# A change to a kernel

A Trainium2 kernel in Tile for eight cores. Each change is traced through the code before it is run; then its result is given, and at the end why.

## The inputs

From the reference program:

~~~python
D_MODEL = 1024
BATCH = 1
SEQ = 512
DEPTH = 2
CHUNK = 64
Q_BLOCK = 128
HEAD_DIM = 64
FOX_HEADS = 4
SB_HEADS = 4
SWA_HEADS = 8
SWA_KV_HEADS = 1
SWA_GROUP = SWA_HEADS // SWA_KV_HEADS
SWA_WINDOW = 128
WINDOW_CHUNKS = SWA_WINDOW // CHUNK
D_MIX = (FOX_HEADS + SB_HEADS + SWA_HEADS) * HEAD_DIM
FOX_W = FOX_HEADS * HEAD_DIM
SB_W = SB_HEADS * HEAD_DIM
SWA_W = SWA_HEADS * HEAD_DIM
SWA_KV_W = SWA_KV_HEADS * HEAD_DIM
IN_SPLITS = (FOX_W, FOX_W, FOX_W, FOX_HEADS, SB_W, SB_W, SB_W, SWA_W, SWA_KV_W, SWA_KV_W)
IN_COLS = sum(IN_SPLITS)
D_FF = 4 * D_MODEL
NUM_BUCKETS = 32
MAX_DISTANCE = 128
EPS = 1e-6
kernel_name = "hymba_style_fox_stickbreak_swa_sink_block"
_drawn_inputs = setup_float32
def setup_float32(seed: int = 0) -> dict:
    key = jax.random.key(0)
    ks = jax.random.split(key, 16)
    f32 = jnp.float32
    def gain(k, shape):
        return 1.0 + 0.02 * jax.random.normal(k, shape, f32)
    return {
        "x": jax.random.normal(ks[0], (BATCH, SEQ, D_MODEL), f32),
        "attn_norm_g": gain(ks[1], (DEPTH, D_MODEL)),
        "w_in": jax.random.normal(ks[2], (DEPTH, D_MODEL, IN_COLS), f32) * D_MODEL ** -0.5,
        "b_forget": jax.random.uniform(ks[3], (DEPTH, FOX_HEADS), f32, minval=1.0, maxval=4.0),
        "fox_q_norm_g": gain(ks[4], (DEPTH, HEAD_DIM)),
        "fox_k_norm_g": gain(ks[5], (DEPTH, HEAD_DIM)),
        "swa_q_norm_g": gain(ks[6], (DEPTH, HEAD_DIM)),
        "swa_k_norm_g": gain(ks[7], (DEPTH, HEAD_DIM)),
        "swa_sinks": 0.5 * jax.random.normal(ks[8], (DEPTH, SWA_HEADS), f32),
        "rel_bias": 0.5 * jax.random.normal(ks[9], (NUM_BUCKETS, SWA_HEADS), f32),
        "group_norm_g": gain(ks[10], (DEPTH, D_MIX)),
        "w_out": jax.random.normal(ks[11], (DEPTH, D_MIX, D_MODEL), f32) * D_MIX ** -0.5,
        "mlp_norm_g": gain(ks[12], (DEPTH, D_MODEL)),
        "w_up": jax.random.normal(ks[13], (DEPTH, D_MODEL, D_FF), f32) * D_MODEL ** -0.5,
        "w_down": jax.random.normal(ks[14], (DEPTH, D_FF, D_MODEL), f32) * D_FF ** -0.5,
    }
def setup_float32(seed=0):
    import zlib
    import numpy as np
    out = dict(_drawn_inputs(seed))
    spreads = {}
    factors = {'fox_q_norm_g': 8.0,
     'fox_k_norm_g': 7.959,
     'swa_q_norm_g': 5.359,
     'swa_k_norm_g': 5.168,
     'swa_sinks': 64.0,
     'group_norm_g': 3.053,
     'mlp_norm_g': 2.999}
    for name, (base, spread) in spreads.items():
        noise = np.random.default_rng([zlib.crc32(name.encode()), seed]).standard_normal(out[name].shape)
        drawn = base * np.exp(spread * noise) if base else spread * noise
        out[name] = jnp.asarray(drawn.astype(out[name].dtype))
    for name, factor in factors.items():
        out[name] = (out[name] * factor).astype(out[name].dtype)
    return out
def setup_inputs():
    return {k: jnp.asarray(v).astype(jnp.bfloat16) for k, v in setup_float32(0).items()}
~~~

## The kernel

This version passes the check below. Lines that stand in the diff are not repeated here, as marked.

~~~python
import math
import numpy as np
import ml_dtypes
import concourse.bass as bass
from concourse import mybir
AF = mybir.ActivationFunctionType
ALU = mybir.AluOpType
AX = mybir.AxisListType
BF = mybir.dt.bfloat16
HF = mybir.dt.float16
F32 = mybir.dt.float32
GROUPS = [list(range(8))]
NEG = -1e30
EPS = 1e-6
L = 2
def input_shard_spec():
    ax = ("core_a", "core_b", "hbm")
    return {"w_up": (None, None, ax), "w_down": (None, ax, None)}
def _bucket(rel):
    half, max_exact = 16, 8
    side = np.where(rel > 0, half, 0)
    n = np.abs(rel)
    n_large = np.maximum(n, max_exact).astype(np.float32)
    large = max_exact + (
        np.log(n_large / np.float32(max_exact)).astype(np.float32)
        / np.float32(math.log(128 / max_exact))
        * np.float32(half - max_exact)
    ).astype(np.int32)
    large = np.minimum(large, half - 1)
    return side + np.where(n < max_exact, n, large)
def _consts():
    p = np.arange(128)[:, None]
    f = np.arange(128)[None, :]
    c = {}
    c["ident"] = (p == f) * 1.0
    c["mean"] = np.full((128, 128), 1 / 1024)
    c["anti"] = (p + f == 127) * 1.0
    c["masku"] = np.where(f > p, NEG, 0.0)
    c["maskt"] = np.where(p > f, NEG, 0.0)
    c["masks"] = np.where(p >= f, NEG, 0.0)
# ... lines 41 to 85 stand in the diff
        tc.sbuf_pool(name="sb", bufs=1) as sb,
        tc.sbuf_pool(name="wk", bufs=1) as wk,
        tc.sbuf_pool(name="bigp", bufs=4) as bigp,
        tc.psum_pool(name="ps", bufs=8) as pp,
    ):
        nc.scalar.preload_act_table_set("natural_log_exp_and_others")
        def ps(name, dt=F32):
            n = 512 if dt == F32 else 1024
            return pp.tile([128, n], dt, tag="b", name=name)
        def big8(name, shape):
            t = bigp.tile([128, 4096], HF, tag="big8", name=name)
            a = t[0:shape[0], :]
            if len(shape) == 3:
                return a.rearrange("p (a b) -> p a b", a=shape[1])
            return a.rearrange("p (a b c) -> p a b c", a=shape[1], b=shape[2])
        mm = nc.tensor.matmul
        act = nc.scalar.activation
# ... lines 103 to 111 stand in the diff
        G1 = sb.tile([32, 128], BF, name="grow1")
        G2 = sb.tile([4, 128], BF, name="grow2")
        sk = sb.tile([128, 2, 2], BF, name="sk")
        W = [sb.tile([128, 8, 385], BF, name=f"w_in{l}") for l in range(L)]
        WO = [sb.tile([128, 8, 1024], BF, name=f"w_o{l}") for l in range(L)]
        WU = [sb.tile([128, 8, 512], BF, name=f"w_u{l}") for l in range(L)]
        WD = [sb.tile([128, 4, 1024], BF, name=f"w_d{l}") for l in range(L)]
        base = pid * 64 + is_sb * 516
        hd4 = pid % 4
        def load_w_in(l):
            src = ins["w_in"][l]
            r = []
            for dst, off, n in (
                (0, base, 64), (64, pid * 64 + 1540, 64), (128, base + 256, 64),
                (192, 2052, 128), (320, base + 512, 64), (384, hd4 + 768, 1),
            ):
                sl = src[:, bass.ds(off, n)] if not isinstance(off, int) else src[:, off:off + n]
                r.append(nc.sync.dma_start(out=W[l][:, :, dst:dst + n], in_=sl.rearrange("(k p) c -> p k c", p=128)))
            return r
        nc.sync.dma_start(out=xo[:], in_=ins["x"][0, bass.ds(pid * 64, 64), :])
        nc.scalar.dma_start(out=G[0:16, :], in_=ins["attn_norm_g"].rearrange("l (c p) -> (l c) p", p=128))
        nc.sync.dma_start(out=cb[:, 0:256], in_=cbig_d[:, 0:256])
# ... lines 134 to 140 stand in the diff
        for i, nm in enumerate(("swa_q_norm_g", "swa_k_norm_g")):
            nc.sync.dma_start(out=G2[2 * i:2 + 2 * i, 64:128], in_=ins[nm][:, :])
        nc.sync.dma_start(out=cb[:, 256:], in_=cbig_d[:, 256:])
        for l in range(L):
            nc.sync.dma_start(out=sk[:, 0, l:l + 1], in_=ins["swa_sinks"][l, bass.ds(pid, 1)].partition_broadcast(128))
            nc.sync.dma_start(out=sk[:, 1, l:l + 1], in_=ins["b_forget"][l, bass.ds(hd4, 1)].partition_broadcast(128))
        nc.scalar.dma_start(out=G1[0:16, :], in_=ins["mlp_norm_g"].rearrange("l (c p) -> (l c) p", p=128))
        for l in range(L):
            nc.scalar.dma_start(
                out=G1[16 + 8 * l:24 + 8 * l, :].rearrange("r (t p) -> r t p", t=2),
                in_=ins["group_norm_g"][l].rearrange("(t r p) -> r t p", t=2, p=64))
        def after(dmas, ins_):
            for d in dmas:
                tc.add_manual_dep(d.ins, ins_.ins.name, mybir.DependencyInfo(
                    mybir.DependencyClass.Sync, mybir.DependencyReason.DATA), reason="load order")
        def load_wo(l):
            return [nc.sync.dma_start(
                out=WO[l][64 * h:64 * h + 64, 4 * q:4 * q + 4, :],
                in_=ins["w_out"][l, 512 * h + 256 * q:512 * h + 256 * q + 256, :].rearrange("(r p) c -> p r c", p=64))
                for q in range(2) for h in range(2)]
        def load_mlp(l):
            r = []
            for q in range(2):
                r.append(nc.sync.dma_start(out=WU[l][:, 4 * q:4 * q + 4, :], in_=ins["w_up"][l, 512 * q:512 * q + 512, :].rearrange("(k p) f -> p k f", p=128)))
            for q in range(2):
                r.append(nc.sync.dma_start(out=WD[l][:, 2 * q:2 * q + 2, :], in_=ins["w_down"][l, 256 * q:256 * q + 256, :].rearrange("(k p) f -> p k f", p=128)))
            return r
        def cst(k):
            o, n = offs[k]
            return cb[:, o:o + n]
        ident, anti, ones, cpre = cst("ident"), cst("anti"), cst("ones"), cst("cpre")
        eps_t = sb.tile([128, 1], F32, name="eps_t")
        nc.vector.memset(eps_t[:], EPS)
        epsc = eps_t[:, 0:1]
        onef = sb.tile([1, 1], F32, name="onef")
        nc.vector.memset(onef[:], 1.0)
        def mean_sq(x, name):
            xsq = wk.tile([128, 8, 64], BF, name="xsq")
# ... lines 179 to 186 stand in the diff
            al = sb.tile([128, 64], F32, name="al" + name)
# ... lines 188 to 197 stand in the diff
                stt(dst[:, c, :], x[:, c, :], gcol[:, gidx + c:gidx + c + 1], al[:], ALU.mult, ALU.mult)
        xres = sb.tile([128, 8, 64], F32, name="xres")
        gcol = sb.tile([128, 48], F32, name="gcol")
        pt = ps("pxo", BF)
        for c in range(8):
            nc.tensor.transpose(pt[:, 64 * c:64 * c + 64], xo[:, 128 * c:128 * c + 128], ident[0:64, 0:64])
        nc.vector.tensor_copy(xres[:].rearrange("p c f -> p (c f)"), pt[:, 0:512])
        pg = ps("pg", BF)
        nc.tensor.transpose(pg[:, 0:16], G[0:16, :], ident[0:16, 0:16])
        nc.vector.tensor_copy(gcol[:, 0:16], pg[:, 0:16])
# ... lines 208 to 214 stand in the diff
                s = slice(2 * p, 2 * p + 2)
# ... lines 216 to 314 stand in the diff
            nc.vector.tensor_scalar(f2[:], f1[:], 30.0, None, ALU.min)
            act(f2[:], f2[:], AF.Exp)
            act(f2[:], f2[:], AF.Ln, bias=1.0)
            nlf = wk.tile([128, 4], F32, name="nlf")
            tt(nlf[:], f1[:], f2[:], ALU.max)
            nh = wk.tile([128, 2, 4], BF, name="nh")
# ... lines 321 to 453 stand in the diff
                    oR[:], msg[:].rearrange("p (s f) -> p s f", s=8), remote_sem=cc.sems[0], rearrange="R p S f -> S p R f")
                cc.wait_inc(cc.sems[0], inc, acquire=[oR[:]])
            sq = wk.tile([128, 8, 64], BF, name="sqo")
            act(sq[:], oR[:], AF.Square)
            og = wk.tile([128, 8, 64], HF, name="og")
            tt(og[:], oR[:], bc(gcol[:, 32 + 8 * l:40 + 8 * l].unsqueeze(2), [128, 8, 64]), ALU.mult)
            pgn = ps("pgn")
            for i in range(4):
                mm(pgn[:, 0:128], cst("mfull"), sq[:, i::4, :], start=(i == 0), stop=False, skip_group_check=True)
            for i in range(4):
                mm(pgn[:, 0:64], cst("mswa"), sq[:, 4 + i, :], start=False, stop=False, skip_group_check=True)
                mm(pgn[:, 64:128], cst("mswa"), sq[:, i, :], start=False, stop=(i == 3), skip_group_check=True)
            Tg = wk.tile([128, 2, 64], F32, name="Tg")
            act(Tg[:].rearrange("p a f -> p (a f)"), pgn[:, 0:128], AF.Ln, bias=epsc)
            act(Tg[:], Tg[:], AF.Exp, scale=-0.5)
            mix = wk.tile([128, 2, 4, 64], HF, name="mix")
            tt(mix[:], og[:].rearrange("p (a r) f -> p a r f", a=2), bc(Tg[:].unsqueeze(2), [128, 2, 4, 64]), ALU.mult)
            mixf = mix[:].rearrange("p a r f -> p (a r) f")
            xm = sb.tile([128, 8, 64], F32, name=f"xm{l}")
            xg = sb.tile([128, 8, 64], HF, name=f"xg{l}")
            hM = big8(f"hM{l}", [128, 8, 8, 64])
            with tc.collective(replica_groups=GROUPS, shared_outs=[hM], sems=4) as cc:
                for p in range(4):
                    px = ps("px")
                    for c in (2 * p, 2 * p + 1):
                        for R in range(8):
                            mm(px[:, 64 * (c % 2):64 * (c % 2) + 64], WO[l][:, R, 128 * c:128 * c + 128], mixf[:, R, :],
                               start=(R == 0), stop=(R == 7), skip_group_check=True)
                    s = slice(2 * p, 2 * p + 2)
                    tt(xm[:, s, :], px[:, 0:128].rearrange("p (c f) -> p c f", c=2), xcur[:, s, :], ALU.add)
                    send_rows(xg, xm, 2 * p, 2 * p + 2, 16 + 8 * l, al)
                    inc = cc.remote_dma_broadcast_einops(hM[:, s], xg[:, s, :], remote_sem=cc.sems[p], repeat="R p c f -> S p c R f")
                    cc.wait_inc(cc.sems[p], inc, acquire=[hM[:, s]])
            pSm = mean_sq(xm, f"m{l}")
            lnm, aln = row_scale(pSm, f"m{l}")
            r2 = sb.tile([128, 64], F32, name=f"r2{l}")
            act(r2[:], lnm[:], AF.Exp, scale=-1.0)
            a2 = sb.tile([128, 64], F32, name=f"a2{l}")
            stt(a2[:], al[:], 256.0, al[:], ALU.mult, ALU.mult)
            ia = sb.tile([128, 64], F32, name=f"ia{l}")
# ... lines 494 to 499 stand in the diff
                    mm(pU[f][:], WU[l][:, k, 128 * f:128 * f + 128], hM[:, k], start=(k == 0), stop=(k == 7))
            U = []
            for f in range(4):
                u = wk.tile([128, 512], HF, name=f"u{f}")
                act(u[:], pU[f][:], AF.Relu, scale=1.0 / 16)
                tt(u[:], u[:], u[:], ALU.mult)
                U.append(u)
            D = big8(f"D{l}", [128, 8, 8, 64])
            DR = big8(f"DR{l}", [128, 8, 8, 64])
            xn = sb.tile([128, 8, 64], F32, name=f"xn{l}")
# ... lines 510 to 516 stand in the diff
            else:
                yT = sb.tile([128, 8, 64], BF, name="yT")
                yrow = sb.tile([64, 4, 256], BF, name="yrow")
                yp = [bigp.tile([128, 4096], BF, tag="big8", name=f"yall{p}")[0:64, :].rearrange("p (a b c) -> p a b c", a=2, b=8) for p in range(2)]
                yall = [yp[p // 2][:, p % 2] for p in range(4)]
                shared = [DR] + yp
                nsem = 8
            xs = wk.tile([128, 8, 64], BF, name="xs")
            with tc.collective(replica_groups=GROUPS, shared_outs=shared, sems=nsem) as cc:
                def down(p):
                    s = slice(2 * p, 2 * p + 2)
                    for c in (2 * p, 2 * p + 1):
                        pD = ps("pD")
                        for f in range(4):
                            mm(pD[:], WD[l][:, f, 128 * c:128 * c + 128], U[f][:], start=(f == 0), stop=(f == 3))
                        dst = D[:, c].rearrange("p s f -> p (s f)")
                        if c % 2 == 0:
                            act(dst, pD[:], AF.Copy)
                        else:
                            nc.vector.tensor_copy(dst, pD[:])
                    inc = cc.remote_dma_broadcast_einops(DR[:, s], D[:, s], remote_sem=cc.sems[p], rearrange="R p c S f -> S p c R f")
                    cc.wait_inc(cc.sems[p], inc, acquire=[DR[:, s]])
                def total(p):
                    s = slice(2 * p, 2 * p + 2)
                    pR = ps("pR")
                    for R in range(8):
                        mm(pR[:, 0:128], ident, DR[:, s, R, :], start=(R == 0), stop=(R == 7))
                    t = wk.tile([128, 2, 64], F32, name="t")
                    tt(t[:], pR[:, 0:128].rearrange("p (c f) -> p c f", c=2), bc(r2[:].unsqueeze(1), [128, 2, 64]), ALU.mult)
                    if not last:
                        tt(xn[:, s, :], t[:], xm[:, s, :], ALU.add)
                        send_rows(xgn, xn, 2 * p, 2 * p + 2, 8, al)
                        inc = cc.remote_dma_broadcast_einops(hN[:, s], xgn[:, s, :], remote_sem=cc.sems[4 + p], repeat="R p c f -> S p c R f")
                        cc.wait_inc(cc.sems[4 + p], inc, acquire=[hN[:, s]])
                        act(xs[:, s, :], xn[:, s, :], AF.Square)
                    else:
                        tt(yT[:, s, :], t[:], xm[:, s, :], ALU.add)
                        py = ps("py", BF)
                        for c in range(2):
                            nc.tensor.transpose(py[0:64, 128 * c:128 * c + 128], yT[:, 2 * p + c, :], ident)
                        nc.vector.tensor_copy(yrow[:, p, :], py[0:64, 0:256])
                        inc = cc.remote_dma_broadcast_einops(yall[p], yrow[:, p, :], remote_sem=cc.sems[4 + p], repeat="R p f -> S p R f")
                        cc.wait_inc(cc.sems[4 + p], inc, acquire=[yall[p]])
                down(0)
                down(1)
                down(2)
                total(0)
                down(3)
                total(1)
                total(2)
                total(3)
# ... lines 568 to 576 stand in the diff
                xcur = xn
                _, al = row_scale(pS2, "n")
                sgat = sG
            else:
                for p in range(4):
                    nc.sync.dma_start(
                        out=out[0, :, 256 * p:256 * p + 256].rearrange("(r p) d -> p r d", p=64), in_=yall[p])
~~~

## The check

Each version is built for the chip and then run in the instruction-level simulator with its race detector on. The run must end, and the outputs must be finite and agree with the reference within bounds. A version can fail by a data race, a semaphore race, a deadlock, NaN or inf, wrong values, a read of memory that it has not written, or a refusal by the build. The simulator fills memory that was never written with NaN and refuses most reads of bytes that still belong to an earlier tile. Tile gives a tile its slot at its first write; tiles of one tag take their slots in the order in which the code first writes them, while other ready work may be reordered; a deadlock over slots is found when the kernel is built. The race detector takes semaphore waits and drains, with what follows from them, as order. Queue order serves between TensorE's matmuls and transposes, except in the row-tile case below; on another engine it does not order a compute instruction's write after an earlier compute instruction's read, whatever the distance. It also counts as data races, when nothing orders them, two engines on one PSUM bank and 32-partition quadrant, reads included; two matmuls from different row tiles of one tiling mode into one bank and quadrant; and two Pool instructions in which different Q7 cores both read or both write the same 16 partitions, the cores being counted from each operand's start partition. A wait on an engine's compute instruction covers its earlier compute instructions. Most reads of SBUF or PSUM bytes last written under another tensor's name are refused, padding included.

## Change 1, to the kernel above

~~~diff
--- before.py
+++ after.py
@@ -41,45 +41,43 @@
     c["ntri"] = np.where(p >= f, -1.0, 0.0)
     c["nones"] = -np.ones((128, 128))
     c["ones"] = np.ones((128, 128))
-    c["cpre"] = (np.arange(128)[:, None] <= np.arange(512)[None, :]) * 1.0
+    c["cpre"] = (p <= f) * 1.0
     c["mfull"] = np.where((p < 64) & (f < 64), 1 / 256, np.where((p >= 64) & (f >= 64), 1 / 512, 0.0))
     c["mswa"] = np.where((p >= 64) & (f >= 64), 1 / 512, 0.0)
     rel = np.arange(192) - 127
     b = _bucket(rel)
-    e = np.zeros((128, 384))
+    e = np.zeros((32, 192))
     for i in range(191):
         e[b[i], i] = 1.0
-        e[b[190 - i], 192 + i] = 1.0
     offs, mats, o = {}, [], 0
     for k, v in c.items():
         offs[k] = (o, v.shape[1])
         o += v.shape[1]
         mats.append(v)
     big = np.concatenate(mats, axis=1).astype(ml_dtypes.bfloat16)
-    oneh = e[0:32].astype(ml_dtypes.bfloat16)
-    blk = np.where((p < 64) & (f < 64), 1 / 64, 0.0) + np.where((p >= 64) & (f >= 64), 1 / 64, 0.0)
-    low = np.where((p >= 64) & (f >= 64), 1 / 64, 0.0)
-    mn = np.stack([blk, low]).astype(ml_dtypes.bfloat16)
-    cf = np.zeros((2, 128, 5), np.float32)
-    cf[:, :, 0] = EPS
-    cf[1, :64, 0] = 1.0
-    cf[:, :, 1] = 1.0
-    cf[1, :64, 1] = 0.0
-    cf[:, :, 2] = 1.0 - cf[:, :, 1]
-    cf[:, :, 3] = EPS
-    cf[:, :, 4] = cf[:, :, 0] / 256.0
-    return big, offs, mn, cf, oneh
+    oneh = e.astype(ml_dtypes.bfloat16)
+    cf = np.zeros((2, 128, 2, 6), np.float32)
+    cf[:, :, 0, 0:4] = 1 / 64
+    cf[:, :, 1, 0:4] = EPS
+    cf[:, :, 1, 4:6] = 1.0
+    cf[1, :, 0, 0::2][:, 0:2] = 0.0
+    cf[1, :, 1, 0::2][:, 0:2] = 1.0
+    fl = np.zeros((2, 128, 2), np.float32)
+    fl[:, :, 0] = 1.0
+    fl[1, :64, 0] = 0.0
+    fl[:, :, 1] = 1.0 - fl[:, :, 0]
+    cf = np.concatenate([cf.reshape(2, 128, 12), fl], axis=2)
+    return big, offs, cf, oneh
 def kernel(tc, ins, outs):
     nc = tc.nc
     pid = nc.partition_id()
     is_sb = pid >= 4
     out = outs[0]
-    big, offs, mn_np, cf_np, oneh_np = _consts()
+    big, offs, cf_np, oneh_np = _consts()
     cbig_d = nc.inline_tensor(big, name="cbig")
-    cmn_d = nc.inline_tensor(mn_np, name="cmn")
     cf_d = nc.inline_tensor(cf_np, name="cf")
     oneh_d = nc.inline_tensor(oneh_np, name="oneh")
-    tab_d = nc.dram_tensor("tab", [8, 2, 192], BF, kind="Internal")
+    tab_d = nc.dram_tensor("tab", [8, 192], BF, kind="Internal")
     def bc(ap, shape):
         return ap.to_broadcast(shape)
     with (
@@ -103,9 +101,8 @@
         tt = nc.vector.tensor_tensor
         stt = nc.vector.scalar_tensor_tensor
         cb = sb.tile([128, big.shape[1]], BF, name="cb")
-        cfm = sb.tile([128, 5], F32, name="cfm")
-        oneh = sb.tile([32, 384], BF, name="oneh_s")
-        cmn = sb.tile([128, 128], BF, name="cmn_s")
+        cfm = sb.tile([128, 14], F32, name="cfm")
+        oneh = sb.tile([32, 192], BF, name="oneh_s")
         xo = sb.tile([64, 1024], BF, name="xo")
         rel = sb.tile([32, 8], BF, name="rel")
         G = sb.tile([16, 128], BF, name="grow")
@@ -134,7 +131,6 @@
         nc.scalar.dma_start(out=rel[:], in_=ins["rel_bias"][:, :])
         nc.scalar.dma_start(out=oneh[:], in_=oneh_d[:, :])
         load_w_in(0)
-        nc.sync.dma_start(out=cmn[:], in_=cmn_d[bass.ds(is_sb, 1)].rearrange("a p c -> (a p) c"))
         nc.sync.dma_start(out=cfm[:], in_=cf_d[bass.ds(is_sb, 1)].rearrange("a p c -> (a p) c"))
         for i, nm in enumerate(("fox_q_norm_g", "fox_k_norm_g")):
             nc.sync.dma_start(out=G2[2 * i:2 + 2 * i, 0:64], in_=ins[nm][:, :])
@@ -179,8 +175,13 @@
             act(xsq[:], x[:], AF.Square)
             pS = ps("pS")
             for c in range(8):
-                mm(pS[:, 0:64], cst("mean"), xsq[:, c, :], start=(c == 0), stop=(c == 7))
+                mm(pS[:, 0:64], cst("mean"), xsq[:, c, :], start=(c == 0), stop=(c == 7), skip_group_check=True)
+            mean_col(pS, xsq)
             return pS
+        def mean_col(pS, xsq):
+            for c in range(8):
+                for h in range(2):
+                    mm(pS[64 * h:64 * h + 64, 64:65], xsq[:, c, :], cst("mean")[:, 0:1], start=(c == 0), stop=(c == 7), skip_group_check=True)
         def row_scale(pS, name):
             ln = sb.tile([128, 64], F32, name="ln" + name)
             act(ln[:], pS[:, 0:64], AF.Ln, bias=epsc)
@@ -188,10 +189,15 @@
             act(al[:], ln[:], AF.Exp, scale=-0.5)
             nc.vector.tensor_scalar(al[:], al[:], 1.0, None, ALU.min)
             return ln, al
-        def scaled_ms(pS, al, name):
-            so = sb.tile([128, 64], F32, name="so" + name)
-            stt(so[:], pS[:, 0:64], EPS, al[:], ALU.add, ALU.mult)
-            tt(so[:], so[:], al[:], ALU.mult)
+        def row_col(pS, name):
+            c = sb.tile([128, 1], F32, name="ac" + name)
+            act(c[:], pS[:, 64:65], AF.Ln, bias=epsc)
+            act(c[:], c[:], AF.Exp, scale=-1.0)
+            nc.vector.tensor_scalar(c[:], c[:], 1.0, None, ALU.min)
+            return c
+        def scaled_ms(pS, al2, name):
+            so = sb.tile([128, 1], F32, name="so" + name)
+            stt(so[:], pS[:, 64:65], EPS, al2[:], ALU.add, ALU.mult)
             return so
         def send_rows(dst, x, c0, c1, gidx, al):
             for c in range(c0, c1):
@@ -208,7 +214,7 @@
         pS0 = mean_sq(xres, "x")
         ln0, al = row_scale(pS0, "x")
         hX = big8("hX", [128, 8, 8, 64])
-        sX = sb.tile([128, 8, 64], F32, name="sX")
+        sX = sb.tile([128, 8], F32, name="sX")
         xgX = sb.tile([128, 8, 64], HF, name="xgX")
         with tc.collective(replica_groups=GROUPS, shared_outs=[hX, sX[:]], sems=5) as cc:
             for p in range(4):
@@ -216,99 +222,114 @@
                 send_rows(xgX, xres, 2 * p, 2 * p + 2, 0, al)
                 inc = cc.remote_dma_broadcast_einops(hX[:, s], xgX[:, s, :], remote_sem=cc.sems[p], repeat="R p c f -> S p c R f")
                 cc.wait_inc(cc.sems[p], inc, acquire=[hX[:, s]])
-            so = scaled_ms(pS0, al, "x")
-            inc = cc.remote_dma_broadcast_einops(sX[:], so[:], remote_sem=cc.sems[4], repeat="R p f -> S p R f")
+            so = scaled_ms(pS0, row_col(pS0, "x"), "x")
+            inc = cc.remote_dma_broadcast_einops(sX[:].unsqueeze(2), so[:], remote_sem=cc.sems[4], repeat="R p f -> S p R f")
             cc.wait_inc(cc.sems[4], inc, acquire=[sX[:]])
         pg = ps("pg2", BF)
         nc.tensor.transpose(pg[:, 0:4], G2[:, :], ident[0:4, 0:4])
         gA = sb.tile([128, 2], F32, name="gA")
         gB = sb.tile([128, 2], F32, name="gB")
-        nc.vector.tensor_scalar(gA[:], pg[:, 0:2], cfm[:, 1:2], cfm[:, 2:3], ALU.mult, ALU.add)
+        nc.vector.tensor_copy(gA[:], pg[:, 0:2])
+        tt(gB[:], gA[:], pg[:, 2:4], ALU.mult)
+        nc.vector.tensor_scalar(gA[:], gB[:], cfm[:, 12:13], cfm[:, 13:14], ALU.mult, ALU.add)
         nc.vector.tensor_scalar(gA[:], gA[:], 0.125, None, ALU.mult)
-        nc.vector.tensor_scalar(gB[:], pg[:, 2:4], cfm[:, 1:2], cfm[:, 2:3], ALU.mult, ALU.add)
         skf = sb.tile([128, 2, 2], F32, name="skf")
         nc.vector.tensor_copy(skf[:], sk[:])
-        VT = sb.tile([128, 4, 4, 64], HF, name="VT")
-        VE = sb.tile([128, 4, 128], HF, name="VE")
-        ES = sb.tile([128, 4, 128], BF, name="ES")
-        nc.gpsimd.memset(VT[:], 1.0)
-        nc.gpsimd.memset(VE[:], 1.0)
-        nc.gpsimd.memset(ES[:], 0.0)
+        RW = sb.tile([128, 4, 6, 64], HF, name="RW")
+        stat = sb.tile([128, 4, 6], F32, name="stat")
+        nc.vector.memset(stat[:], 0.0)
         BR = sb.tile([128, 2, 128], BF, name="BR")
-        BT = sb.tile([128, 4, 64], BF, name="BT")
         pt = ps("ptab")
-        mm(pt[0:8, 0:384], rel[:, :], oneh[:, :], start=True, stop=True)
-        tab_s = sb.tile([8, 384], BF, name="tab_s")
-        nc.vector.tensor_copy(tab_s[:], pt[0:8, 0:384])
-        nc.sync.dma_start(out=tab_d[:, :, :].rearrange("h a c -> h (a c)"), in_=tab_s[:])
-        def toep_ap(which, start, np_, nf):
-            a = tab_d[bass.ds(pid, 1), which, start:start + nf]
+        mm(pt[0:8, 0:192], rel[:, :], oneh[:, :], start=True, stop=True)
+        tab_s = sb.tile([8, 192], BF, name="tab_s")
+        nc.vector.tensor_copy(tab_s[:], pt[0:8, 0:192])
+        nc.sync.dma_start(out=tab_d[:, :], in_=tab_s[:])
+        def toep_ap(start, np_, nf):
+            a = tab_d[bass.ds(pid, 1), start:start + nf]
             return bass.AP(a.tensor, a.offset, [[1, np_], [1, nf]])
-        for h in range(2):
-            nc.sync.dma_start(out=BR[64 * h:64 * h + 64, 1, :], in_=toep_ap(0, 0, 64, 128))
-        nc.sync.dma_start(out=BT[:, 1, :], in_=toep_ap(1, 0, 128, 64))
-        nc.sync.dma_start(out=BT[0:64, 2, :], in_=toep_ap(1, 64, 64, 64))
-        nc.sync.dma_start(out=BT[64:128, 2, :], in_=toep_ap(1, 0, 64, 64))
+        nc.sync.dma_start(out=BR[0:64, 1, :], in_=toep_ap(0, 64, 128))
+        nc.sync.dma_start(out=BR[64:128, 1, 0:64], in_=toep_ap(64, 64, 64))
+        nc.sync.dma_start(out=BR[64:128, 1, 64:128], in_=toep_ap(0, 64, 64))
         nc.vector.tensor_copy(BR[:, 0, :], BR[:, 1, :])
-        nc.vector.memset(BR[64:128, 0, 0:64], NEG)
-        nc.vector.tensor_copy(BT[:, 0, :], BT[:, 2, :])
-        nc.vector.memset(BT[0:64, 0, :], NEG)
-        nc.vector.tensor_copy(BT[:, 3, :], BT[:, 1, :])
+        nc.vector.memset(BR[64:128, 0, 64:128], NEG)
         late = load_wo(0) + load_mlp(0)
         pg = ps("pg3", BF)
         nc.tensor.transpose(pg[:, 0:32], G1[:, :], ident[0:32, 0:32])
         nc.vector.tensor_copy(gcol[:, 16:48], pg[:, 0:32])
-        def swa_rows(l, QT, KT):
+        def normed(l, pj, sgat, QT, KT, ff):
+            sc = wk.tile([128, 4, 6], F32, name="sc")
+            for h in range(2):
+                r = slice(64 * h, 64 * h + 64)
+                tt(sc[r], bc(sgat[r, h::2].unsqueeze(2), [64, 4, 6]), bc(cfm[r, 6:12].unsqueeze(1), [64, 4, 6]), ALU.mult)
+            T = wk.tile([128, 4, 6], F32, name="T")
+            sq = wk.tile([128, 4, 256], F32, name="sq")
+            for j in range(4):
+                act(sq[:, j, :], pj[j][:, 0:256], AF.Square)
+                nc.vector.tensor_reduce(stat[:, j, 0:4], sq[:, j, :].rearrange("p (g d) -> p g d", g=4), AX.X, ALU.add)
+            for j in range(4):
+                tt(T[:, j, :], stat[:, j, :], cfm[:, 0:6], ALU.mult)
+                tt(T[:, j, :], T[:, j, :], sc[:, j, :], ALU.add)
+                act(T[:, j, :], T[:, j, :], AF.Ln)
+                act(T[:, j, :], T[:, j, :], AF.Exp, scale=-0.5)
+                if ff is not None:
+                    act(ff[:, j:j + 1], pj[j][:, 384:385], AF.Copy, scale=T[:, j, 5:6])
+                tt(RW[:, j], pj[j][:, 0:384].rearrange("p (g d) -> p g d", g=6), bc(T[:, j, :].unsqueeze(2), [128, 6, 64]), ALU.mult)
+                pt = ps("pqk")
+                for i in range(2):
+                    mm(pt[:, 128 * i:128 * i + 128], RW[:, j, 2 * i:2 * i + 2, :], ident, start=True, stop=True, skip_group_check=True)
+                r = slice(128 * j, 128 * j + 128)
+                nc.vector.tensor_scalar(QT[:, r], pt[:, 0:128], gA[:, l:l + 1], None, ALU.mult)
+                act(KT[:, r], pt[:, 128:256], AF.Copy)
+        def swa_softmax(l, QT, KT):
             zr = ps("zr")
             mm(zr[:, 0:128], anti, BR[:, 0, :], start=True, stop=False, skip_group_check=True)
             mm(zr[:, 128:512], anti, bc(BR[:, 1:2, :], [128, 3, 128]), start=False, stop=False, skip_group_check=True)
             for c in range(8):
                 j, o = c // 2, c % 2
-                ks = 64 * (c - 1)
-                lo = 64 if c == 0 else 0
-                mm(zr[64 * o:64 * o + 64, 128 * j + lo:128 * j + 128], QT[64:128, 64 * c:64 * c + 64],
-                   KT[64:128, ks + lo:ks + 128], start=False, stop=True, skip_group_check=True)
-            return zr
-        def swa_max(l, zr):
+                q = QT[64:128, 64 * c:64 * c + 64]
+                if o:
+                    mm(zr[64:128, 128 * j:128 * j + 128], q, KT[64:128, 64 * c - 64:64 * c + 64], start=False, stop=True, skip_group_check=True)
+                else:
+                    mm(zr[0:64, 128 * j:128 * j + 64], q, KT[64:128, 64 * c:64 * c + 64], start=False, stop=True, skip_group_check=True)
+                    if c:
+                        mm(zr[0:64, 128 * j + 64:128 * j + 128], q, KT[64:128, 64 * c - 64:64 * c], start=False, stop=True, skip_group_check=True)
             mx = wk.tile([128, 4], F32, name="mx")
             nc.vector.tensor_reduce(mx[:], zr[:].rearrange("p (j k) -> p j k", j=4), AX.X, ALU.max)
-            nm = wk.tile([128, 4], BF, name="nm")
+            nm = wk.tile([128, 4], F32, name="nm")
             nc.vector.tensor_scalar(nm[:], mx[:], skf[:, 0, l:l + 1], -1.0, ALU.max, ALU.mult)
             es = wk.tile([128, 4], F32, name="es")
             act(es[:], nm[:], AF.Exp, bias=skf[:, 0, l:l + 1])
-            nc.vector.tensor_copy(ES[:, :, 0:64], bc(es[:].unsqueeze(2), [128, 4, 64]))
-            return nm
-        def swa_exp(l, QT, KT, nm):
-            zt = ps("zt")
-            mm(zt[:, 0:128], anti, BT[:, 0:2, :], start=True, stop=False, skip_group_check=True)
-            mm(zt[:, 128:512], anti, bc(BT[:, 2:4, :].unsqueeze(1), [128, 3, 2, 64]), start=False, stop=False, skip_group_check=True)
-            for j in range(4):
-                mm(zt[:, 128 * j:128 * j + 128], bc(nm[:, j:j + 1], [128, 128]), ident, start=False, stop=False, skip_group_check=True)
-            for c in range(8):
-                q = QT[64:128, 64 * c:64 * c + 64]
-                o = zt[:, 64 * c:64 * c + 64]
-                if c % 2:
-                    mm(o, KT[64:128, 64 * (c - 1):64 * (c + 1)], q, start=False, stop=True, skip_group_check=True)
-                else:
-                    mm(zt[0:64, 64 * c:64 * c + 64], KT[64:128, 64 * c:64 * c + 64], q, start=False, stop=True, skip_group_check=True)
-                    if c:
-                        mm(zt[64:128, 64 * c:64 * c + 64], KT[64:128, 64 * (c - 1):64 * c], q, start=False, stop=True, skip_group_check=True)
-            pT = wk.tile([128, 512], HF, name="pTs")
-            act(pT[:], zt[:], AF.Exp)
-            return pT
-        def swa_av(l, pT, msg):
-            po = ps("pos")
-            for j in range(4):
-                mm(po[:, 128 * j:128 * j + 128], ES[:, j, :], ident, start=(j == 0), stop=False, skip_group_check=True)
+            P = wk.tile([128, 512], HF, name="Ps")
+            sm = wk.tile([128, 4], F32, name="sms")
+            for j in range(4):
+                act(P[:, 128 * j:128 * j + 128], zr[:, 128 * j:128 * j + 128], AF.Exp, bias=nm[:, j:j + 1], accum_out=sm[:, j:j + 1])
+            tt(sm[:], sm[:], es[:], ALU.add)
+            nc.vector.reciprocal(sm[:], sm[:])
+            return P, sm
+        def swa_out(P, rs, po):
+            pt = ps("pts")
+            for j in range(4):
+                dg = wk.tile([128, 128], HF, name=f"dgs{j}")
+                nc.vector.tensor_scalar(dg[:], ident, rs[:, j:j + 1], None, ALU.mult)
+                mm(pt[:, 128 * j:128 * j + 128], P[:, 128 * j:128 * j + 128], dg[:], start=True, stop=True, skip_group_check=True)
+            PT = wk.tile([128, 512], HF, name="PTs")
+            act(PT[:], pt[:], AF.Copy)
             for c in range(8):
                 j = c // 2
-                lhs = VT[:, j, 0:2, :] if c % 2 else VE[:, j, :]
-                mm(po[:, 64 * c:64 * c + 64], lhs, pT[:, 64 * c:64 * c + 64], start=False, stop=True, skip_group_check=True)
-            rc = wk.tile([128, 512], F32, name="rcs")
-            act(rc[64:128, :], po[0:64, :], AF.Ln)
-            act(rc[64:128, :], rc[64:128, :], AF.Exp, scale=-1.0)
-            tt(msg[64:128, :], po[64:128, :], rc[64:128, :], ALU.mult)
-        def fox(l, QT, KT, ff, msg):
+                o = po[64:128, 64 * c:64 * c + 64]
+                p = PT[:, 64 * c:64 * c + 64]
+                if c % 2:
+                    mm(o, RW[:, j, 4, :], p, start=True, stop=True, skip_group_check=True)
+                else:
+                    mm(o, RW[0:64, j, 4, :], p[0:64], start=True, stop=(c == 0), skip_group_check=True)
+                    if c:
+                        mm(o, RW[64:128, j - 1, 4, :], p[64:128], start=False, stop=True, skip_group_check=True)
+        def send(po, msg):
+            act(msg[:, 0:256], po[:, 0:256], AF.Copy)
+            nc.vector.tensor_copy(msg[:, 256:512], po[:, 256:512])
+        def fox(l, pj, sgat, QT, KT, msg):
+            ff = wk.tile([128, 4], F32, name="ff")
+            normed(l, pj, sgat, QT, KT, ff)
             f1 = wk.tile([128, 4], F32, name="f1")
             nc.vector.tensor_scalar(f1[:], ff[:], skf[:, 1, l:l + 1], -1.0, ALU.add, ALU.mult)
             f2 = wk.tile([128, 4], F32, name="f2")
@@ -321,133 +342,103 @@
             nc.vector.tensor_copy(nh[:, 0, :], nlf[:])
             tt(nh[:, 1, :], nlf[:], nh[:, 0, :], ALU.subtract)
             pc = ps("pc")
-            mm(pc[:, 0:4], cpre[:, 0:128], nh[:, 0, :], start=True, stop=False, skip_group_check=True)
-            mm(pc[:, 0:4], cpre[:, 0:128], nh[:, 1, :], start=False, stop=False, skip_group_check=True)
+            mm(pc[:, 0:4], cpre, nh[:, 0, :], start=True, stop=False, skip_group_check=True)
+            mm(pc[:, 0:4], cpre, nh[:, 1, :], start=False, stop=False, skip_group_check=True)
             for i in range(3):
                 for h in range(2):
                     mm(pc[:, i + 1:4], ones, bc(nh[:, h, i:i + 1], [128, 3 - i]), start=False, stop=(i == 2 and h == 1), skip_group_check=True)
-            ncum = wk.tile([128, 4], F32, name="ncum")
-            nc.vector.tensor_copy(ncum[:], pc[:, 0:4])
-            zr = swa_rows(l, QT, KT)
-            nm_s = swa_max(l, zr)
-            mp = wk.tile([128, 4], F32, name="mp")
+            nch = wk.tile([128, 2, 4], BF, name="nch")
+            nc.vector.tensor_copy(nch[:, 0, :], pc[:, 0:4])
+            tt(nch[:, 1, :], pc[:, 0:4], nch[:, 0, :], ALU.subtract)
+            Ps, rs = swa_softmax(l, QT, KT)
+            po = ps("po")
+            Pf, nmf, smf = [], wk.tile([128, 4], F32, name="nmf"), wk.tile([128, 4], F32, name="smf")
             for j in range(4):
                 n = 128 * (j + 1)
                 z = ps("zrow")
-                first = True
+                mm(z[:, 128 * j:n], ident, cst("masku"), start=True, stop=False, skip_group_check=True)
                 for i in range(j + 1):
                     for h in range(2):
-                        mm(z[:, 128 * i:n], bc(nh[:, h, i:i + 1], [128, 128]), cpre[:, 0:n - 128 * i], start=first, stop=False, skip_group_check=True)
-                        first = False
-                mm(z[:, 128 * j:n], ident, cst("masku"), start=False, stop=False, skip_group_check=True)
+                        mm(z[:, 128 * i:128 * i + 128], bc(nch[:, h, i:i + 1], [128, 128]), ident, start=(i < j and h == 0), stop=False, skip_group_check=True)
                 mm(z[:, 0:n], QT[0:64, 128 * j:n], KT[0:64, 0:n], start=False, stop=True, skip_group_check=True)
-                nc.vector.tensor_reduce(mp[:, j:j + 1], z[:, 0:n], AX.X, ALU.max)
-            pTs = swa_exp(l, QT, KT, nm_s)
-            nm = wk.tile([128, 4], BF, name="nmf")
-            nc.vector.tensor_scalar(nm[:], mp[:], -1.0, None, ALU.mult)
-            pTf = []
-            for kb in range(4):
-                n = 512 - 128 * kb
+                nc.vector.tensor_reduce(nmf[:, j:j + 1], z[:, 0:n], AX.X, ALU.max, negate=True)
+                P = wk.tile([128, 512], HF, name=f"Pf{j}")
+                act(P[:, 0:n], z[:, 0:n], AF.Exp, bias=nmf[:, j:j + 1], accum_out=smf[:, j:j + 1])
+                Pf.append(P)
+            swa_out(Ps, rs, po)
+            for j in range(4):
+                n = 128 * (j + 1)
+                nc.vector.reciprocal(smf[:, j:j + 1], smf[:, j:j + 1])
+                dg = wk.tile([128, 128], HF, name=f"dgf{j}")
+                nc.vector.tensor_scalar(dg[:], ident, smf[:, j:j + 1], None, ALU.mult)
+                pt = ps("ptf")
+                for i in range(j + 1):
+                    mm(pt[:, 128 * i:128 * i + 128], Pf[j][:, 128 * i:128 * i + 128], dg[:], start=True, stop=True, skip_group_check=True)
+                PT = wk.tile([128, 512], HF, name=f"PT{j}")
+                if j % 2:
+                    nc.vector.tensor_copy(PT[:, 0:n], pt[:, 0:n])
+                else:
+                    act(PT[:, 0:n], pt[:, 0:n], AF.Copy)
+                for i in range(j + 1):
+                    mm(po[0:64, 128 * j:n], RW[:, i, 5, :], PT[:, 128 * i:128 * i + 128], start=(i == 0), stop=(i == j), skip_group_check=True)
+            send(po, msg)
+        def stick(l, pj, sgat, QT, KT, msg):
+            normed(l, pj, sgat, QT, KT, None)
+            zs, ls = [], []
+            for j in range(4):
+                n = 128 * (j + 1)
                 z = ps("zT")
-                mm(z[:, 0:128], ident, cst("maskt"), start=True, stop=False, skip_group_check=True)
-                for j in range(kb, 4):
-                    mm(z[:, 128 * (j - kb):128 * (j - kb) + 128], bc(nm[:, j:j + 1], [128, 128]), ident, start=False, stop=False, skip_group_check=True)
-                mm(z[:, 0:n], KT[0:64, 128 * kb:128 * kb + 128], QT[0:64, 128 * kb:512], start=False, stop=True, skip_group_check=True)
-                p = wk.tile([128, 512], HF, name=f"pT{kb}")
-                act(p[:, 0:n], z[:, 0:n], AF.Exp, bias=ncum[:, kb:kb + 1])
-                pTf.append(p)
-            swa_av(l, pTs, msg)
-            po = ps("po")
-            for kb in range(4):
-                mm(po[:, 128 * kb:512], VT[:, kb, 2:4, :], pTf[kb][:, 0:512 - 128 * kb], start=(kb == 0), stop=(kb == 3), skip_group_check=True)
-            rc = wk.tile([128, 512], F32, name="rcf")
-            act(rc[0:64, :], po[64:128, :], AF.Ln)
-            act(rc[0:64, :], rc[0:64, :], AF.Exp, scale=-1.0)
-            tt(msg[0:64, :], po[0:64, :], rc[0:64, :], ALU.mult)
-        def stick(l, QT, KT, ff, msg):
-            zs, ls = [], []
-            for kb in range(4):
-                n = 512 - 128 * kb
-                z = ps("zT")
-                mm(z[:, 0:n], KT[0:64, 128 * kb:128 * kb + 128], QT[0:64, 128 * kb:512], start=True, stop=False, skip_group_check=True)
-                mm(z[:, 0:128], ident, cst("masks"), start=False, stop=True, skip_group_check=True)
-                a = wk.tile([128, 512], F32, name=f"az{kb}")
+                for i in range(j + 1):
+                    mm(z[:, 128 * i:128 * i + 128], KT[0:64, 128 * i:128 * i + 128], QT[0:64, 128 * j:n], start=True, stop=False, skip_group_check=True)
+                mm(z[:, 128 * j:n], ident, cst("masks"), start=False, stop=True, skip_group_check=True)
+                a = wk.tile([128, 512], F32, name=f"az{j % 2}")
                 nc.vector.tensor_scalar(a[:, 0:n], z[:, 0:n], 30.0, None, ALU.min)
                 act(a[:, 0:n], a[:, 0:n], AF.Exp)
                 act(a[:, 0:n], a[:, 0:n], AF.Ln, bias=1.0)
-                lt = wk.tile([128, 512], HF, name=f"lt{kb}")
+                lt = wk.tile([128, 512], HF, name=f"Pf{j}")
                 stt(lt[:, 0:n], z[:, 0:n], 60000.0, a[:, 0:n], ALU.min, ALU.max)
                 zs.append(z)
                 ls.append(lt)
-            zr = swa_rows(l, QT, KT)
-            nm_s = swa_max(l, zr)
-            pTs = swa_exp(l, QT, KT, nm_s)
-            ats = [None] * 4
-            for kb in (3, 2, 1, 0):
-                n = 512 - 128 * kb
-                z = zs[kb]
-                for jb in range(kb, 4):
-                    m = 512 - 128 * jb
-                    mm(z[:, n - m:n], cst("ntri") if jb == kb else cst("nones"), ls[jb][:, 0:m], start=False, stop=(jb == 3), skip_group_check=True)
-                p = wk.tile([128, 512], HF, name=f"pT{kb}")
+            Ps, rs = swa_softmax(l, QT, KT)
+            po = ps("po")
+            ats = []
+            for j in range(4):
+                n = 128 * (j + 1)
+                z = zs[j]
+                for i in range(j + 1):
+                    lt = ls[j][:, 128 * i:128 * i + 128]
+                    mm(z[:, 128 * i:128 * i + 128], cst("ntri"), lt, start=False, stop=(i == j), skip_group_check=True)
+                    if i:
+                        mm(z[:, 0:128 * i], cst("nones"), bc(lt.unsqueeze(1), [128, i, 128]), start=False, stop=(i == j), skip_group_check=True)
+                p = wk.tile([128, 512], HF, name=f"PT{j}")
                 act(p[:, 0:n], z[:, 0:n], AF.Exp)
-                ats[kb] = p
-            swa_av(l, pTs, msg)
-            po = ps("po")
-            for kb in range(4):
-                mm(po[0:64, 128 * kb:512], VT[:, kb, 2, :], ats[kb][:, 0:512 - 128 * kb], start=(kb == 0), stop=(kb == 3), skip_group_check=True)
-            nc.vector.tensor_copy(msg[0:64, :], po[0:64, :])
+                ats.append(p)
+            swa_out(Ps, rs, po)
+            for j in range(4):
+                for i in range(j + 1):
+                    mm(po[0:64, 128 * j:128 * j + 128], RW[:, i, 5, :], ats[j][:, 128 * i:128 * i + 128], start=(i == 0), stop=(i == j), skip_group_check=True)
+            send(po, msg)
         hT = hX.rearrange("p c r f -> p c (r f)")
         xcur = xres
         sgat = sX
         for l in range(L):
-            pA, pB = ps("pA"), ps("pB")
-            pV = [ps(f"pV{j}") for j in range(4)]
-            for k in range(8):
-                mm(pA[:], W[l][:, k, 0:128], hT[:, k, :], start=(k == 0), stop=(k == 7))
-                mm(pB[:], W[l][:, k, 128:256], hT[:, k, :], start=(k == 0), stop=(k == 7))
+            pj = [ps(f"pj{j}") for j in range(4)]
+            for ks in ((0, 1), (2, 3), (4, 5), (6, 7)):
                 for j in range(4):
-                    mm(pV[j][:, 0:129], hT[:, k, 128 * j:128 * j + 128], W[l][:, k, 256:385], start=(k == 0), stop=(k == 7))
-            sflat = sgat[:].rearrange("p r f -> p (r f)")
-            sx = sb.tile([128, 512], HF, name="sx")
-            nc.vector.tensor_scalar(sx[:], sflat, cfm[:, 4:5], None, ALU.mult)
-            pr = ps("prc")
-            for j in range(4):
-                mm(pr[:, j:j + 1], sflat[0:1, 128 * j:128 * j + 128], onef[:], start=True, stop=True)
-            rcol = sb.tile([128, 4], F32, name="rcol")
-            act(rcol[:], pr[:, 0:4], AF.Ln)
-            act(rcol[:], rcol[:], AF.Exp, scale=-0.5)
-            QT = sb.tile([128, 512], HF, name=f"QT{l}")
-            KT = sb.tile([128, 512], HF, name=f"KT{l}")
-            for pX, dst, g in ((pB, KT, gB), (pA, QT, gA)):
-                sq = wk.tile([128, 512], HF, name="sq")
-                act(sq[:], pX[:], AF.Square, scale=1.0 / 16)
-                pn = ps("pn")
-                mm(pn[:], cmn[:], sq[:], start=True, stop=False)
-                T = wk.tile([128, 512], F32, name="T")
-                mm(pn[:], ident, sx[:], start=False, stop=True)
-                act(T[:], pn[:], AF.Ln, scale=256.0)
-                act(T[:], T[:], AF.Exp, scale=-0.5)
-                stt(dst[:], pX[:], g[:, l:l + 1], T[:], ALU.mult, ALU.mult)
-            ff = sb.tile([128, 4], F32, name=f"ff{l}")
-            for j in range(4):
-                o = VT[:, j, 1:3, :]
-                i = pV[j][:, 0:128].rearrange("p (a d) -> p a d", a=2)
-                last_v = nc.vector.tensor_scalar(o, i, rcol[:, j:j + 1], None, ALU.mult)
-                nc.vector.tensor_scalar(ff[:, j:j + 1], pV[j][:, 128:129], rcol[:, j:j + 1], None, ALU.mult)
+                    for k in ks:
+                        mm(pj[j][:, 0:385], hT[:, k, 128 * j:128 * j + 128], W[l][:, k, :], start=(k == 0), stop=(k == 7))
             if l == 0:
                 late += load_w_in(1)
             else:
                 late = load_wo(1) + load_mlp(1)
-            if l:
-                after(late, last_v)
-            nc.gpsimd.tensor_copy(VE[0:64, :, 64:128], VT[0:64, :, 1, :])
-            nc.gpsimd.tensor_copy(VE[64:128, 1:4, 64:128], VT[64:128, 0:3, 1, :])
+                after(late, last_d)
+            QT = sb.tile([128, 512], HF, name=f"QT{l}")
+            KT = sb.tile([128, 512], HF, name=f"KT{l}")
             msg = sb.tile([128, 512], HF, name=f"msg{l}")
             with tc.If(pid < 4) as cmp:
-                fox(l, QT, KT, ff, msg)
+                fox(l, pj, sgat, QT, KT, msg)
             with cmp.Else():
-                stick(l, QT, KT, ff, msg)
+                stick(l, pj, sgat, QT, KT, msg)
             oR = sb.tile([128, 8, 64], HF, name=f"oR{l}")
             with tc.collective(replica_groups=GROUPS, shared_outs=[oR[:]], sems=1) as cc:
                 inc = cc.remote_dma_broadcast_einops(
@@ -494,6 +485,7 @@
             nc.vector.reciprocal(ia[:], a2[:])
             stt(r2[:], ia[:], 65536.0, r2[:], ALU.mult, ALU.mult)
             al = aln
+            al2 = row_col(pSm, f"m{l}")
             pU = [ps(f"pU{f}") for f in range(4)]
             for k in range(8):
                 for f in range(4):
@@ -510,7 +502,7 @@
             last = l == L - 1
             if not last:
                 hN = big8(f"hN{l}", [128, 8, 8, 64])
-                sG = sb.tile([128, 8, 64], F32, name=f"sG{l}")
+                sG = sb.tile([128, 8], F32, name=f"sG{l}")
                 xgn = sb.tile([128, 8, 64], HF, name=f"xgn{l}")
                 shared = [DR, hN, sG[:]]
                 nsem = 9
@@ -568,9 +560,12 @@
                 if not last:
                     pS2 = ps("pS2")
                     for c in range(8):
-                        mm(pS2[:, 0:64], cst("mean"), xs[:, c, :], start=(c == 0), stop=(c == 7))
-                    so = scaled_ms(pS2, al, "n")
-                    inc = cc.remote_dma_broadcast_einops(sG[:], so[:], remote_sem=cc.sems[8], repeat="R p f -> S p R f")
+                        mm(pS2[:, 0:64], cst("mean"), xs[:, c, :], start=(c == 0), stop=(c == 7), skip_group_check=True)
+                    mean_col(pS2, xs)
+                    so = scaled_ms(pS2, al2, "n")
+                    mcol = nc.vector.tensor_copy(gB[:, 0:1], so[:])
+                    last_d = mcol
+                    inc = cc.remote_dma_broadcast_einops(sG[:].unsqueeze(2), so[:], remote_sem=cc.sems[8], repeat="R p f -> S p R f")
                     cc.wait_inc(cc.sems[8], inc, acquire=[sG[:]])
             if not last:
                 hT = hN.rearrange("p c r f -> p c (r f)")
~~~

### Trace

1. The diff in order.
   - `_consts`: `cpre` shrinks to 128x128, `oneh` becomes 32x192, `cmn` goes, and `cf` becomes [2,128,14].
   - Tiles: `cfm` [128,14], `oneh`, and DRAM `tab` [8,192]. The `cmn` load goes.
   - `mean_col`, `row_col`, `scaled_ms`: a per-token column at `pS[:, 64:65]`.
   - `sX`/`sG` become [128,8]; `gA` takes the product of both gains; `VT`, `VE`, `ES`, `BT` go; `RW` and `stat` are new.
   - `normed`, `swa_softmax`, `swa_out`, `send` replace the SWA helpers; `fox` and `stick` are rewritten row-wise.
   - The projection goes into four `pj` banks, read inside the `If`/`Else`; the late loads hang on `last_d`.
   - `al2`, `mcol` and the `sG` send serve the layer's end.

2. Constants. `cf[1, :, 0, 0::2][:, 0:2]` is a view of columns 0 and 2, so on the stick-breaking cores groups 0 and 2 (q and k) get factor 0 and addend 1. Columns 12 and 13 are the flags `gA` uses. The reshape gives 12 columns plus 2, which matches `cfm` at 14. The `w_in` layout is q, swa q, k, swa k, swa v, v, forget, which matches groups 0 to 5 and column 384. The constants agree.

3. Does `mean_col` damage the row means? `pS[:, 0:64]` ends at c=7 before the column matmuls start. Each h then clears the bits of its own two quadrants, and nothing adds to columns 0:64 again. Both halves use K=128 from partition 0, so there is one row tile and two column tiles. Column 64 on partition 64h+t holds token t. This closes.

4. Is the gathered statistic indexed right? `sX[p, R]` is token 64R + p%64. In `normed`, `sgat[r, h::2]` on rows 64h.. takes R = 2j+h, hence token 128j+64h+t, which is partition 64h+t of `pj[j]`. `so` is (ms+EPS)·al², with `al2` = min(exp(-ln), 1). `T` is then rsqrt(stat/64 + EPS·s) for normed groups and rsqrt(s) for values. `stat` columns 4:6 are zeroed by the memset. This closes.

5. Is `last_d` bound before its use? It is set at l=0 under `if not last` in the body of `kernel`, and `after(late, last_d)` runs only at l=1. `gB[:, 0:1]` has no reader left by then. It is bound.

6. Slots of tag "b". `pj` takes four of eight and is read in both branches. If the four stay held through `fox`, four remain: `pqk`, `pc`, `zr`, each `zrow`, then `pts` and `po` with `ptf`, each consumed before long. In `stick`, four `zT`, `zr`, `pts` and `po` come to at most seven live once `pj` is freed after `normed`. When the builder frees a tile used in both branches is not printed, so no deadlock is established.

7. The window mask. `anti` maps output row p to `BR` row 127-p, so `BR[64:128, 0, 64:128] = NEG` lands on `zr[0:64, 64:128]`, the missing previous chunk of c=0. The first matmul of `zr` starts, and columns 128:512 are overwritten with their bits clear and then added to. The later matmuls all use `QT[64:128]`, one row tile. `zr` closes.

8. Do row tiles meet in `swa_out`? For an even c above 0 the lines are `mm(o, RW[0:64, j, 4, :], p[0:64], start=True, stop=(c == 0), ...)` and `mm(o, RW[64:128, j - 1, 4, :], p[64:128], start=False, stop=True, ...)`.
   - c=0: one matmul, K=64 from partition 0, M=64 into `po[64:128, 0:64]`.
   - c=1: K=128, no split.
   - c=2: the first reads partitions 0:64 of `RW[:, 1]` and `PT` (row tile 0) and writes `po[64:128, 128:192]`. The second reads partitions 64:128 (row tile 64) and writes the same 64 columns.
   - c=4 and c=6 repeat this.
   
   Both instructions are 64 rows by 64 columns, so one tiling mode. They write the same bank in quadrants 2 and 3, and nothing stands between them but the queue.

9. Does something order that pair? The Trainium skill's PSUM page says different row tiles may not access one bank at the same time, that software must keep them apart, and that two writes from different row tiles of one mode into one bank and quadrant raise the collision. The check states that queue order does not serve across row tiles. The dependency between two TensorE instructions yields no semaphore, and the code adds none. The removed code joined the halves through `VE` into one K=128 operand, so that join is what went. The pair is unordered, in both branches and both layers.

10. Are the accumulation bits right in `stick`? For j=1 the loop `mm(z[:, 128 * i:...], ..., start=True, ...)` writes columns 0:128, then columns 128:256 with a start. The skill's PSUM page says a start clears the bits of the whole 2 KiB bank over the quadrants written, here all four. So columns 0:128 have clear bits when `cst("ntri")` arrives with start=False, and it overwrites the logits. For j=3, columns 0:384 lose theirs. This gives finite but wrong values.

11. The same question in `fox`. For j=1, `masku` starts on columns 128:256, then i=0, h=0 starts on columns 0:128 and clears those bits. At i=1, h=0 the matmul has start=False and overwrites the mask, so causality is lost in the diagonal block. For j=3, the starts at i=1 and i=2 also clear earlier columns, and the QK matmul overwrites their cumulative forget term. This too is a value fault.

12. Remaining places. `BR` is filled by three DMAs before its copies. `RW` columns for all groups are written in `normed` before `swa_out` reads them. `send` reads all of `po`, whose two halves are both written. The `toep_ap` DRAM reads of `tab` stay within 191 of 192 elements. These close.

13. Weighing. Steps 10 and 11 would show only when the outputs are compared at the end. Step 8 is met earlier, in layer 0 on every core and on every schedule, because the row tiles are fixed by operand partitions and no wait separates the pair. The forecast is a race on the `po` bank, reported before any comparison of values.

Verdict before the run: it fails with a data race (chance of passing: 6 in 100).

### Result

The version failed with a data race.

~~~text
concourse.bass_interp.WorkerRaceCondition: Worker process crashed during simulation: 1 (exit code 1), 2 (exit code 1), 3 (exit code 1), 4 (exit code 1), 5 (exit code 1), 6 (exit code 1), 8 (exit code 1)
Worker 1 raised bass_rust.PsumBankConflict: PSUM bank conflict (core 0): PE WRITE(po_426) and the earlier PE WRITE(po_426) both use PSUM bank 3, partitions 64-95, and nothing orders them: the earlier instruction is PE instruction #264 and engine PE is only synchronized with PE instructions through #258. PSUM collision: two Tensor Engine matmuls from different row tiles (stationary operands at SBUF partitions 0 and 64, tiling mode 64x64) write the same PSUM bank quadrant (partitions 64-127 and 64-127) without ordering. The PE array runs different row tiles of one tiling mode concurrently; on tr [cut]
Prior Instruction I-490 :  PE Matmult out=[dt.float32@po_426_set+32896:[[512, 64], [1, 64]]] in=[dt.float16@PTs_486_set+128:[[512, 64], [1, 64]], dt.float16@RW_246_set+640:[[1536, 64], [1, 64]]] start_tensor_calc=True stop_tensor_calc=False tile_size=(64, 64) tile_position=(0, 64) ldweights=False  layer=timed_kernel
Current Instruction I-491 :  PE Matmult out=[dt.float32@po_426_set+32896:[[512, 64], [1, 64]]] in=[dt.float16@PTs_486_set+32896:[[512, 64], [1, 64]], dt.float16@RW_246_set+98560:[[1536, 64], [1, 64]]] start_tensor_calc=False stop_tensor_calc=True tile_size=(64, 64) tile_position=(64, 64) ldweights=False  layer=timed_kernel
Prior Instruction Traceback:
File "kernel.py", line 439, in kernel
fox(l, pj, sgat, QT, KT, msg)
File "kernel.py", line 368, in fox
swa_out(Ps, rs, po)
File "kernel.py", line 324, in swa_out
mm(o, RW[0:64, j, 4, :], p[0:64], start=True, stop=(c == 0), skip_group_check=True)
Fil
~~~

## Trying a fix

Step 8 found it: instructions I-490 and I-491 are the two halves at c=2, stationary operands at partitions 0 and 64, mode 64x64, both writing `po_426` quadrants 2 and 3. A repair must join the halves into one 128-row operand. Steps 10 and 11 hold and are mended too.

~~~diff
--- before.py
+++ after.py
@@ -315,14 +315,13 @@
             PT = wk.tile([128, 512], HF, name="PTs")
             act(PT[:], pt[:], AF.Copy)
+            VJ = wk.tile([128, 3, 64], HF, name="VJ")
+            nc.vector.tensor_copy(VJ[0:64, :, :], RW[0:64, 1:4, 4, :])
+            nc.vector.tensor_copy(VJ[64:128, :, :], RW[64:128, 0:3, 4, :])
             for c in range(8):
                 j = c // 2
                 o = po[64:128, 64 * c:64 * c + 64]
                 p = PT[:, 64 * c:64 * c + 64]
-                if c % 2:
-                    mm(o, RW[:, j, 4, :], p, start=True, stop=True, skip_group_check=True)
-                else:
-                    mm(o, RW[0:64, j, 4, :], p[0:64], start=True, stop=(c == 0), skip_group_check=True)
-                    if c:
-                        mm(o, RW[64:128, j - 1, 4, :], p[64:128], start=False, stop=True, skip_group_check=True)
+                v = RW[:, j, 4, :] if c % 2 or c == 0 else VJ[:, j - 1, :]
+                mm(o, v, p, start=True, stop=True, skip_group_check=True)
         def send(po, msg):
             act(msg[:, 0:256], po[:, 0:256], AF.Copy)
@@ -360,5 +359,5 @@
                 for i in range(j + 1):
                     for h in range(2):
-                        mm(z[:, 128 * i:128 * i + 128], bc(nch[:, h, i:i + 1], [128, 128]), ident, start=(i < j and h == 0), stop=False, skip_group_check=True)
+                        mm(z[:, 128 * i:128 * i + 128], bc(nch[:, h, i:i + 1], [128, 128]), ident, start=False, stop=False, skip_group_check=True)
                 mm(z[:, 0:n], QT[0:64, 128 * j:n], KT[0:64, 0:n], start=False, stop=True, skip_group_check=True)
                 nc.vector.tensor_reduce(nmf[:, j:j + 1], z[:, 0:n], AX.X, ALU.max, negate=True)
@@ -390,5 +389,5 @@
                 z = ps("zT")
                 for i in range(j + 1):
-                    mm(z[:, 128 * i:128 * i + 128], KT[0:64, 128 * i:128 * i + 128], QT[0:64, 128 * j:n], start=True, stop=False, skip_group_check=True)
+                    mm(z[:, 128 * i:128 * i + 128], KT[0:64, 128 * i:128 * i + 128], QT[0:64, 128 * j:n], start=(i == 0), stop=False, skip_group_check=True)
                 mm(z[:, 128 * j:n], ident, cst("masks"), start=False, stop=True, skip_group_check=True)
                 a = wk.tile([128, 512], F32, name=f"az{j % 2}")
~~~

Every matmul into `po[64:128]` now spans 128 rows, so no second row tile exists. At c=0 the upper rows of `PT` are exact zeros, from the masked exponentials. One start per logit bank keeps every bit set for later adds. `VJ` costs 384 bytes per partition and no PSUM slot. What remains is a value or ordering fault past the point the first run reached, mostly in rounding; a pass is likelier than not. Chance of passing: 77 in 100.

The patched version passed the check.

The patched version passed, so the row-tile pair is gone: a cure, not run on a chip. It gives up the direct read of `RW` at even `c` above 0 for two VectorE copies that TensorE waits for. "A repair must join the halves" is too strong: two 128-row matmuls on zero-padded operands would also stay in one row tile. The two start flags were not tested alone; no further place is shown to mend.

## Why change 1 failed

The rule that decides the case stands in the check's text and on the Trainium skill's PSUM page: queue order does not serve between two TensorE writes from different row tiles of one tiling mode into one bank and quadrant. The removed `VE` protected these lines, since it held both half-chunks in one operand of 128 partitions.

The second fault's rule is from the same page: a start clears the written-bits of the whole bank over the quadrants written, so a group still open in other columns is overwritten by its next matmul without a start. The old `stick` and `fox` had one start per logit bank.

The first hazard is the chip's own as well: that page measured error 1004 at four or more fp32 columns per matmul, and here there are 64 (this kernel not run on a chip).

The trace in hindsight. The forecast was right, and steps 8 and 9, which hold, decided it. Steps 10 and 11 hold by the printed code, but the failing run ended before any comparison of values, and the patched version mends all places at once, so no run shows the value fault alone. Step 6 left the release of slots open; the failing version was already built and simulated, which rules out a deadlock over slots there, and the patched version, which adds no PSUM tile, builds and passes too.

To carry over. When a change puts two matmuls of one tiling mode on different row tiles, as when it splits a contraction over partitions 0:64 and 64:128, check whether both write one PSUM bank and quadrant with no wait between them, since queue order does not keep different row tiles apart.
